# A change to a kernel

A Trainium2 kernel in raw Bass. Each change is traced through the code before it is run; then its result is given, and at the end why.

## The inputs

From the reference program:

~~~python
D_MODEL = 1024
BATCH = 1
SEQ = 512
DEPTH = 1
MEM_LEN = 256
EPS = 1e-6
SSD_HEADS = 16
SSD_HEAD_DIM = 64
SSD_WIDTH = SSD_HEADS * SSD_HEAD_DIM
SSD_GROUPS = 4
SSD_STATE = 128
CONV_WIDTH = 4
SSD_CHUNK = 128
CONV_CH = SSD_WIDTH + 2 * SSD_GROUPS * SSD_STATE
DA_HEADS = 8
DA_HEAD_DIM = 64
DA_V_DIM = 2 * DA_HEAD_DIM
DA_WIDTH = DA_HEADS * DA_V_DIM
Q_BLOCK = 128
NUM_BUCKETS = 32
MAX_DISTANCE = 128
IN_SIZES = (SSD_WIDTH, CONV_CH, SSD_HEADS, DA_WIDTH, DA_WIDTH, DA_WIDTH)
IN_WIDTH = SSD_WIDTH + CONV_CH + SSD_HEADS + 3 * DA_WIDTH
MIX_WIDTH = SSD_WIDTH + DA_WIDTH
CROSS_HEADS = 4
CROSS_HEAD_DIM = D_MODEL // CROSS_HEADS
D_FF = 2816
N_ATTN_HEADS = 8
HEAD_DIM = 64
ATTN_WIDTH = N_ATTN_HEADS * HEAD_DIM
CONV_GROUPS = 8
CONV_WIDTH_2 = 512
CONV_K = 3
D_FF_2 = 4 * D_MODEL
PLE_DIM = 256
SPLIT_SIZES = (ATTN_WIDTH, ATTN_WIDTH, ATTN_WIDTH, CONV_WIDTH_2, CONV_WIDTH_2, CONV_WIDTH_2, D_MODEL, D_MODEL)
D_IN = sum(SPLIT_SIZES)
_drawn_inputs = setup_inputs
def setup_inputs(seed=0):
    out = dict(first_inputs(seed))
    for name, value in second_inputs(seed + 1).items():
        if name != "x":
            out[name + "_2"] = value
    return out
def setup_inputs(seed=0):
    import zlib
    import numpy as np
    out = dict(_drawn_inputs(seed))
    spreads = {}
    factors = {'norm_ffn1_w': 3.701,
     'conv_b': 5.553,
     'd_skip': 5.176,
     'ssd_norm_w': 3.892,
     'subln_w': 4.89,
     'norm_cross_w': 8.0,
     'norm_mem_w': 8.0,
     'norm_ffn2_w': 6.735,
     'g_ple_2': 23.659}
    for name, (base, spread) in spreads.items():
        noise = np.random.default_rng([zlib.crc32(name.encode()), seed]).standard_normal(out[name].shape)
        drawn = base * np.exp(spread * noise) if base else spread * noise
        out[name] = __import__('jax').numpy.asarray(drawn.astype(out[name].dtype))
    for name, factor in factors.items():
        out[name] = (out[name] * factor).astype(out[name].dtype)
    return out
~~~

## The kernel

This version passes the check below. Parts that the changes do not touch are left out, as marked.

~~~python
from contextlib import ExitStack
import numpy as np
import concourse.bass as bass
from concourse import mybir
F32 = mybir.dt.float32
F32R = mybir.dt.float32r
ALU = mybir.AluOpType
ACT = mybir.ActivationFunctionType
AX_X = mybir.AxisListType.X
ds = bass.ds
P = 128
S = 512
TT = S // P
D = 1024
# ... lines 15 to 24 left out
NEG = -3.0e38
MASK = 1.0e30
SH, SHD, SG, SN = 16, 64, 4, 128
GH = SH // SG
# ... lines 29 to 76 left out
def build(nc, wstream, xT, memT, pT, cols_d, rows_d, wdt_d, relb_d, consts_d, onehot_d, pen_d, out):
    ctx = ExitStack()
    with ctx:
        sems = {}
        def sem(name):
            if name not in sems:
                sems[name] = ctx.enter_context(nc.semaphore(name))
            return sems[name]
# ... lines 85 to 102 left out
        def tok(a):
# ... lines 104 to 126 left out
        square = fixed("square", [S])
        rfin_row = fixed("rfin_row", [S])
# ... lines 129 to 137 left out
        rstd_col = fixed("rstd_col", [TT])
# ... lines 139 to 145 left out
        def at(name, kb, shape, dt=F32):
            off = REGION + int(kb * 1024)
            size = int(np.prod(shape)) * 4
            assert off + size <= REGION_END, (name, off + size - REGION_END)
            return nc.alloc_sbuf_tensor_at(name, [P] + shape, dt, offset=off)
        ident, tri_le, ones, flip, neg_ge, neg_ones, tri_lt = (consts[:, i * P:(i + 1) * P] for i in range(7))
# ... lines 152 to 168 left out
        sumsq2 = at("sumsq2", 88, [S])
        square2 = at("square2", 90, [S])
        z_tok = at("z_tok", 0, [TT, D])
        bc = at("bc", 16, [8, S])
        xs_tok = at("xs_tok", 32, [TT, D])
        xs_T = at("xs_T", 48, [8, S])
        conv_in = at("conv_in", 92.5, [S + 3])
        conv_acc = at("conv_acc", 88.5, [S])
        dt_pre = at("dt_pre", 70.5, [TT, SH])
        dt_T = at("dt_T", 64, [S])
        dt_exp = at("dt_exp", 70.75, [TT, SH])
        dt_ln = at("dt_ln", 71, [TT, SH])
        dt = at("dt", 71.25, [TT, SH])
        a_row = at("a_row", 71.5, [SH])
        la = at("la", 71.75, [TT, SH])
        cum = at("cum", 72, [TT, SH])
        ecum = at("ecum", 72.5, [TT, SH])
        to_end = at("to_end", 72.75, [TT, SH])
        e_end = at("e_end", 73, [TT, SH])
        c_dec = at("c_dec", 73.25, [TT, SH])
        cb_m = at("cb_m", 74.5, [2, P])
        b_tok = at("b_tok", 75.5, [2, P])
# ... lines 191 to 196 stand in the diff
        y_a = at("y_a", 92.5, [GH, SHD])
        y_b = at("y_b", 93.5, [GH, SHD])
        y_c = at("y_c", 94.5, [GH, SHD])
        ysq_tmp = at("ysq_tmp", 69, [GH * SHD])
        ys_hi = at("ys_hi", 16, [DC, S], F32R)
        ys_lo = at("ys_lo", 32, [DC, S], F32R)
        q_T = at("q_T", 48, [AH, S])
        k_T = at("k_T", 64, [AH, S])
        v_tok = at("v_tok", 80, [TT, D])
        NB = P * (1 + 2 + 3 + 4)
        def in_gx(name, kb, shape):
            assert kb * 1024 + int(np.prod(shape)) * 4 <= 2 * DC * S * 4
            return nc.alloc_sbuf_tensor_at(name, [P] + shape, F32, offset=GX_HI + int(kb * 1024))
        prob = in_gx("prob", 4, [2, 2, NB])
        w_T = in_gx("w_T", 24, [NB])
        o_sq = in_gx("o_sq", 29, [S])
        lam_tmp = in_gx("lam_tmp", 29, [SHD])
        rsum = in_gx("rsum", 31, [2, 8])
        rrec = in_gx("rrec", 31.125, [2, 8])
        amin = in_gx("amin", 31.25, [2, 8])
        o_root = in_gx("o_root", 31.5, [TT * AH])
        o_rstd = in_gx("o_rstd", 31.625, [TT * AH])
# ... lines 219 to 226 left out
        bias_h = [square, rfin_row]
# ... lines 228 to 257 left out
        cacc = square
# ... lines 259 to 266 left out
        br_b = at("br_b", 90, [S])
        br_m = at("br_m", 92, [S])
        y_o2 = at("y_o2", 0, [DC, S])
        post_sq = at("post_sq", 56, [DC, S])
        early_sq = at("early_sq", 2, [4, HT])
        def post_square(name, idx):
            a, m = divmod(idx, DC)
            return early_sq[:, idx, :] if name == "pmlp" and idx < 4 else post_sq[:, m, tok(a)]
        post_sum = rfin_row
        up_hi = at("up_hi", 16, [HC, S], F32R)
        up_lo = at("up_lo", 48, [HC, S], F32R)
        f_acc = at("f_acc", 80, [DC, S])
        up_t = at("up_t", 0, [S])
        up_a = at("up_a", 2, [S])
        p_T = at("p_T", 4, [2, S])
        p_hi = at("p_hi", 8, [2, S], F32R)
        p_lo = at("p_lo", 12, [2, S], F32R)
        ple_t = at("ple_t", 16, [2, S])
        ple_g = at("ple_g", 20, [2, S])
        PLE_BANK = {0: 2, 1: 3, 2: 4, 3: 5, 4: 3, 5: 4, 6: 5, 7: 0}
        PROJ_BANK = {0: 0, 1: 1, 2: 6, 3: 2, 4: 1, 5: 6, 6: 2, 7: 3}
        PLE_UNIT = {m: UNIT0["ple2a"] + n for m, n in enumerate((0, 1, 2, 3, 6, 7, 9, 10))}
        PROJ_UNIT = {j: UNIT0["ple2a"] + n for j, n in enumerate((4, 5, 8, 11))}
# ... lines 290 to 295 stand in the diff
        unit_lo = sem("unit_lo")
        unit_done = sem("unit_done")
        tile_free = sem("tile_free")
        def wait(eng, s, value):
            if not isinstance(value, int) or value > 0:
                eng.wait_ge(s, value)
        def blocks(eng, n, body, peel=0):
            for i in range(peel):
                body(i)
            if n - peel == 1:
                body(n - 1)
            elif n > peel:
                with eng.Fori(peel, n) as i:
                    body(i)
        SIDE = 28
        KP = KH // 2
        def side_tiles(p, slot):
            n = 2 + 6 * p + 2 * slot
            return tuple(i for i in (n, n + 1) if i < SIDE)
        SIDE_BANK = [1, 0] + [0, 1, 0, 1, 0, 1] + [0, 1, 1, 0, 1, 0] * 3 + [0, 1]
        def side_before(n):
            same = [i for i in range(n) if SIDE_BANK[i] == SIDE_BANK[n]]
            return same[-1] + 1 if same else 0
# ... lines 319 to 333 left out
        def _(pool):
            def split_unit(r, s, parts=4):
                pool.wait_ge(unit_hi, r * RING + (s + 1))
                for q in range(parts):
                    part = slice(q * UNIT // 4, (q + 1) * UNIT // 4)
                    ins = nc.gpsimd.tensor_tensor(w_lo[:, s, part], w_raw[:, s, part], w_hi[:, s, part].bitcast(F32),
                                                  ALU.subtract)
                ins.then_inc(unit_lo, 1)
# ... lines 342 to 345 left out
            def post_sums(name, a, e):
                for idx in range(a, e):
                    h = tok(idx // DC)
# ... lines 349 to 378 left out
        def _(pe):
# ... lines 380 to 385 left out
            def tiles(stage, rhs, chunks, body, peel=0, ready=None, n=S, hooks=(), banks=2, together=1, count=0):
# ... lines 387 to 389 left out
                def block_of(i):
# ... lines 391 to 405 left out
                    for j in range(start, body):
                        T = TILE0[stage] + i * body + j
                        wait(pe, tile_free, T - banks + 1)
# ... lines 409 to 422 left out
            def split_tail(stage, rhs, chunks, hooks):
# ... lines 424 to 426 left out
                for a in range(2):
                    for j in range(count):
# ... lines 429 to 435 left out
                        for k in range(chunks):
# ... lines 437 to 439 left out
                            mm = products(U % RING, k % UC, bank[n % 2][:, 0:HT], [r[:, tok(a)] for r in rhs(k)],
# ... lines 441 to 447 left out
            def group_by_halves(stage, name, hooks):
                at_block = dict(hooks)
                def part(a, k, j):
                    if a == 0 and k == 0:
                        pe.wait_ge(unit_lo, UNIT0[stage] + j + 1)
                    mm = products((UNIT0[stage] + j) % RING, k, bank[2 + j][:, tok(a)],
                                  [r[:, tok(a)] for r in gx(k)], k == 0, k == DC - 1)
# ... lines 455 to 487 left out
            def half_norm(name, summed, a):
                def stat():
                    pe.wait_ge(sem("summed"), sum_count(summed, SQUARES[summed] + 1 - (0 if a else SPLIT["o2" if summed == "o2" else "down_b"][1])))
                    for t in range(2):
                        mm = nc.tensor.matmul(bank[7 - a][:, t:t + 1], sumsq[:, (2 * a + t) * P:(2 * a + t + 1) * P],
                                              ones[:, 0:1], start=True, stop=True)
                    mm.then_inc(norm_sem("stat"), 1)
                def row():
                    pe.wait_ge(norm_sem("col"), norm_count("col", f"{name}{a}", 1))
                    for t in range(2):
                        mm = nc.tensor.matmul(bank[7 - a][:, t * P:(t + 1) * P],
                                              rstd_col[:, 2 * a + t:2 * a + t + 1].to_broadcast([P, P]), ident,
# ... lines 500 to 502 left out
            def token_group(stage, g, lhs, n_tiles, group, order_of=(2, 3, 4, 5), between=None):
                for u in range(4):
                    U = UNIT0[stage] + 4 * g + u
                    pe.wait_ge(unit_lo, U + 1)
                    for t in range(n_tiles):
                        if u == 0 and group:
                            pe.wait_ge(sem("token_free"), group - n_tiles + t + 1)
# ... lines 510 to 520 left out
                    if between:
                        between(4 * g + u)
            def norm_hooks(name, summed, stats=1, together=1):
                def stat():
# ... lines 525 to 532 left out
                    for s in range(stats):
                        src = sumsq2 if s else post_sum if summed in POSTS else sumsq
                        for t in range(TT):
                            mm = nc.tensor.matmul(bank[7][:, s * TT + t:s * TT + t + 1], src[:, t * P:(t + 1) * P],
                                                  ones[:, 0:1], start=True, stop=True)
                    mm.then_inc(norm_sem("stat"), 1)
                def row():
                    pe.wait_ge(norm_sem("col"), norm_count("col", name, 1))
                    for t in range(TT):
                        mm = nc.tensor.matmul(bank[7][:, t * P:(t + 1) * P],
                                              rstd_col[:, t:t + 1].to_broadcast([P, P]), ident, start=True, stop=True)
                    mm.then_inc(norm_sem("row"), 1)
                    if stats == 2:
                        pe.wait_ge(norm_sem("ready"), norm_count("ready", name, 1))
                        for t in range(TT):
                            mm = nc.tensor.matmul(bank[7][:, t * P:(t + 1) * P],
                                                  root_col[:, TT + t:TT + t + 1].to_broadcast([P, P]), ident,
# ... lines 550 to 565 left out
            mm.then_inc(sem("brow_sum"), 1)
            ffn("ffn1", "n_ffn1", "load")
            tiles("xbc", gx, DC, 4, peel=1, ready=gx_ready("ffn1_out"), hooks=norm_hooks("n_mix", "ffn1_out"))
            pe.wait_ge(sem("wdt_lo"), 1)
            for k in range(DC):
                nc.tensor.matmul(bank[6][0:SH, :], wdt_hi[:, k, :], gx_hi[:, k, :], start=(k == 0), stop=False)
                nc.tensor.matmul(bank[6][0:SH, :], wdt_hi[:, k, :], gx_lo[:, k, :], start=False, stop=False)
                mm = nc.tensor.matmul(bank[6][0:SH, :], wdt_lo[:, k, :], gx_hi[:, k, :], start=False,
                                      stop=(k == DC - 1))
            mm.then_inc(sem("dt_mm"), 1)
            def turn_x(j):
                pe.wait_ge(sem("xbc_silu"), j + 1)
                wait(pe, sem("xs_copied"), j - 1)
                for t in range(TT):
                    mm = nc.tensor.transpose(bank[j % 2][:, t * P:(t + 1) * P],
                                             xs_T[:, j, t * P:(t + 1) * P], ident)
                mm.then_inc(sem("xs_turned"), 1)
            def between_z(u):
                if u == 0:
                    pe.wait_ge(tile_free, TILE0["q"])
                    pe.wait_ge(sem("dt_copied"), 1)
                    for t in range(TT):
                        mm = nc.tensor.transpose(bank[6][:, t * SH:(t + 1) * SH], dt_T[0:SH, t * P:(t + 1) * P],
# ... lines 589 to 616 stand in the diff
                if t > 0:
                    wait(pe, sem("cell_done"), n - SG + 1)
                    mm = nc.tensor.matmul(bank[4 + b][:, 2 * P:4 * P], bc[:, SG + g, t * P:(t + 1) * P],
                                          state[:, g, :, :], start=True, stop=True)
                mm = nc.tensor.matmul(bank[6 + b][:, 0:2 * P], b_tok[:, b, :], xdte[:, b, :, :],
                                      start=True, stop=True)
                mm.then_inc(sem("cell_y"), 1)
            def q_half(n):
                c, half = n // 2, n % 2
                if half == 0:
                    pe.wait_ge(unit_lo, UNIT0["q"] + c + 1)
                    pe.wait_ge(tile_free, TILE0["q"] + c)
                for k in range(4 * half, 4 * half + 4):
                    mm = products((UNIT0["q"] + c) % RING, k, bank[0][:, :], gx(k), k == 0, k == DC - 1)
                if half == 1:
                    mm.then_inc(unit_done, 1)
# ... lines 633 to 639 stand in the diff
                    q_half(n)
                if n > 0:
                    ssd_back(n - 1)
            def turn_y(j):
                if j == 0:
                    pe.wait_ge(sem("y_norm"), TT * SG)
                wait(pe, sem("ys_lo"), j - 1)
                for t in range(TT):
                    mm = nc.tensor.transpose(bank[6 + j % 2][:, t * P:(t + 1) * P],
                                             z_tok[:, t, j * P:(j + 1) * P], ident)
                mm.then_inc(sem("ys_turned"), 1)
            pe.wait_ge(tile_free, TILE0["k"])
            tiles("k", gx, DC, 4)
            for g in range(2):
                token_group("v", g, (gx_hi, gx_lo), TT, 8 + 4 * g, between=turn_y)
            pe.wait_ge(sem("token_free"), 16)
            pe.wait_ge(tile_free, TILE0["mix_ssd"])
            def ssd_part(h, ks):
                if ks[0] == 0:
                    pe.wait_ge(unit_lo, UNIT0["mix_ssd"] + h + 1)
                    pe.wait_ge(tile_free, TILE0["mix_ssd"] + h)
                for k in ks:
                    mm = products((UNIT0["mix_ssd"] + h) % RING, k, bank[1][:, :], (ys_hi[:, k, :], ys_lo[:, k, :]),
# ... lines 663 to 665 left out
            def score(h, i, c):
                n = h * 8 + i * 2 + c
                wait(pe, sem("score_read"), n - 2)
# ... lines 669 to 671 left out
            def turn(h):
# ... lines 673 to 676 left out
                for j in range(TT):
                    for i in range(j, TT):
                        base = 2 * P * (j == 3)
                        mm = nc.tensor.transpose(
                            bank[5 + min(j, 2)][:, base + (i - j) * P:base + (i - j + 1) * P],
                            prob[:, h % 2, 0, P * (i * (i + 1) // 2 + j):P * (i * (i + 1) // 2 + j + 1)], ident)
                mm.then_inc(sem("turned"), 1)
            def values(h):
                pe.wait_ge(sem("wT_dve"), 2 * (h + 1))
                pe.wait_ge(sem("wT_act"), h + 1)
                wait(pe, sem("o_nrmd"), h if h < AH - 1 else h - 1)
                wait(pe, sem("o_copied"), h)
# ... lines 689 to 696 left out
            def head_stat(h):
# ... lines 698 to 702 left out
                for t in range(TT):
                    mm = nc.tensor.matmul(bank[STAT_BANK[h]][:, STAT_AT + t:STAT_AT + t + 1],
                                          o_sq[:, t * P:(t + 1) * P], ones[:, 0:1], start=True, stop=True)
                mm.then_inc(sem("o_stat"), 1)
            def head_row(h):
                pe.wait_ge(sem("o_col"), h + 1)
                for t in range(TT):
                    mm = nc.tensor.matmul(bank[ROW_BANK[h]][:, t * P:(t + 1) * P],
                                          o_rstd[:, h * TT + t:h * TT + t + 1].to_broadcast([P, P]), ident,
# ... lines 712 to 760 left out
            def m_stat():
                pe.wait_ge(sem("m_sum"), DC + 1)
                for t in range(MT):
                    mm = nc.tensor.matmul(bank[6][:, t:t + 1], m_sum[:, t * P:(t + 1) * P], ones[:, 0:1],
                                          start=True, stop=True)
                mm.then_inc(sem("m_stat"), 1)
            def m_rows():
                pe.wait_ge(sem("m_col"), 1)
                for t in range(MT):
                    mm = nc.tensor.matmul(bank[6][:, t * P:(t + 1) * P], m_rstd[:, t:t + 1].to_broadcast([P, P]),
                                          ident, start=True, stop=True)
# ... lines 772 to 795 left out
            pe.wait_ge(sem("token_free"), 20)
# ... lines 797 to 803 left out
            def x_score(n):
                hd, i = n // TT, n % TT
                wait(pe, sem("x_exp"), n - 1)
# ... lines 807 to 812 left out
            def x_turn(n):
                hd, i = n // TT, n % TT
                pe.wait_ge(sem("x_prob"), n + 1)
                if i == 0:
                    wait(pe, sem("x_pT"), 2 * hd)
                for kk in range(MT):
                    mm = nc.tensor.transpose(bank[5 + kk][:, i * P:(i + 1) * P],
                                             px[:, n % 4, kk * P:(kk + 1) * P], ident)
                mm.then_inc(sem("x_turned"), 1)
            def x_values(hd):
                pe.wait_ge(sem("x_pT"), 2 * (hd + 1))
                for e in range(2):
                    wait(pe, sem("ox_lo"), 2 * hd + e - 1)
# ... lines 826 to 858 left out
            def stick_z(p):
                wait(pe, sem("w_exp"), 2 * p)
# ... lines 861 to 884 left out
            def stick_values(h):
                pe.wait_ge(sem("w_masked"), h + 1)
                if h % 2 == 0:
                    pe.wait_ge(tile_free, TILE0["conv2"] + side_tiles(h // 2 + 1, 0)[0] + 1)
                    wait(pe, sem("o2_lo"), h // 2)
# ... lines 890 to 897 left out
            pe.wait_ge(sem("token_free"), 24)
# ... lines 899 to 984 left out
        def _(act):
            chain = [0]
            def link(ins):
                chain[0] += 1
                ins.then_inc(sem("act_chain"), 1)
                act.wait_ge(sem("act_chain"), chain[0])
            def round_unit(v, j):
# ... lines 992 to 998 left out
                wait(act, unit_done, v - RING + 1)
                nc.scalar.copy(w_hi[:, j, :], w_raw[:, j, :]).then_inc(unit_hi, 1)
# ... lines 1001 to 1006 left out
            def norm(name, stats=1, width=D):
                act.wait_ge(norm_sem("stat"), norm_count("stat", name, 1))
                if stats == 1:
                    ins = nc.scalar.activation(root_col[:, 0:TT], bank[7][:, 0:TT], ACT.Sqrt, bias=eps_col[:, :],
                                               scale=1.0 / width)
                else:
                    ins = nc.scalar.activation(root_col[:, :], bank[7][:, 0:2 * TT], ACT.Copy, scale=1.0 / width)
                ins.then_inc(norm_sem("root"), 1)
            def next_operand(stage, weight, i, j, m, T, src, src_ready):
                act.wait_ge(src_ready, T)
                act.wait_ge(sem("summed"), sum_count(stage, m + 1))
                nc.scalar.activation(square[:, :], tile_of(src, m), ACT.Square).then_inc(sem("squared"), 1)
# ... lines 1019 to 1035 left out
            def token_evac(stage, g, dst, scale, n_tiles, func, factor, between=None):
                act.wait_ge(*factor)
                for u in range(4):
                    ahead(stage, 0, 4, 4 * g + u)
                    if between:
                        between(4 * g + u)
                act.wait_ge(unit_done, UNIT0[stage] + 4 * g + 4)
                for t in range(n_tiles):
                    nc.scalar.activation(dst[:, t, g * S:(g + 1) * S], bank[2 + t][:, :], func,
                                         scale=scale[:, t:t + 1]).then_inc(sem("token_free"), 1)
            def ffn(name, norm_name, weight, out_peel=0):
                def block_of(i):
                    for j in range(2):
# ... lines 1049 to 1056 left out
                        nc.scalar.activation(ff_silu[:, :], ff_gate[:, :], ACT.Silu).then_inc(sem("ffn_silu"), 1)
# ... lines 1058 to 1060 left out
                        nc.scalar.copy(tile_of(ff_hi, c), ff_act[:, :]).then_inc(sem("ffn_act_hi"), 1)
                blocks(act, FC // 2, block_of, peel=1)
                residual_stage(f"{name}_out", weight, 3) if name == "ffn1" else final_residual()
            def final_residual():
                def block_of(i):
                    for j in range(4):
# ... lines 1067 to 1071 left out
                        nc.scalar.activation(square[:, :], tile_of(x, m), ACT.Square)\
# ... lines 1073 to 1086 left out
            for dst, src in ((consts[:, :], consts_d), (wdt[:, :, :], wdt_d),
                             (rows[:, :], bass.AP(rows_d.tensor, 0, [[0, P], [1, NROWS]]))):
# ... lines 1089 to 1093 left out
            for m in range(DC):
# ... lines 1095 to 1099 left out
                nc.scalar.activation(square[:, :], x[:, m, :], ACT.Square).then_inc(sem("squared"), 1)
# ... lines 1101 to 1103 left out
            nc.scalar.copy(wdt_hi[:, :, :], wdt[:, :, :]).then_inc(sem("wdt_hi"), 1)
            act.wait_ge(sem("brow_out"), 16)
            act.dma_start(bias_t, bass.AP(bias_r.tensor, 0, [[BIAS_W + 1, AH], [0, P], [1, BIAS_W + 1]]))\
               .then_inc(sem("bias_spread"), 16)
            ffn("ffn1", "n_ffn1", "norm_mix_w")
            def xbc(x_part):
                def block_of(i):
                    for j in range(4):
                        c = i * 4 + j
                        ahead("xbc", i, 4, j)
                        if first(i) and j == 0:
                            norm("n_mix")
                        act.wait_ge(sem("xbc_conv"), c * 4 + 4)
                        dst = tile_of(xs_T, c) if x_part else tile_of(bc, c - 8)
                        nc.scalar.activation(dst, conv_acc[:, :], ACT.Silu).then_inc(sem("xbc_silu"), 1)
                return block_of
            for i in range(2):
                xbc(True)(i)
            with act.Fori(2, 4) as i:
                xbc(False)(i)
            z_factor = (norm_sem("col"), norm_count("col", "n_mix", 1))
            token_evac("z", 0, z_tok, rstd_col, TT, ACT.Silu, z_factor)
            act.wait_ge(sem("dt_clamped"), 1)
            link(nc.scalar.activation(dt_exp[:, :, :], dt_exp[:, :, :], ACT.Exp))
# ... lines 1128 to 1152 stand in the diff
                    wait(act, sem("y_squared"), n - 2)
                    nc.scalar.activation(ysq_tmp[:, :], z_tok[:, t, g * 256:(g + 1) * 256], ACT.Square,
                                         accum_out=y_sq[:, n - 2:n - 1]).then_inc(sem("y_squared"), 1)
            act.wait_ge(sem("y_squared"), TT * SG)
            nc.scalar.activation(y_root[:, :], y_sq[:, :], ACT.Sqrt, bias=eps_col[:, :], scale=1.0 / 256)\
              .then_inc(sem("y_rooted"), 1)
            def load_bias(h):
                act.dma_start(bias_h[h % 2][:, :], bass.AP(bias_t.tensor, h * P * (BIAS_W + 1) + P - 1, [[BIAS_W, P], [1, S]]))\
                   .then_inc(sem(f"bias_in{h % 2}"), 16)
            act.wait_ge(sem("summed"), sum_count("ffn1_out", DC + 1))
            act.wait_ge(sem("bias_spread"), 16)
            load_bias(0)
            load_bias(1)
            just_round("k")
            v_factor = (norm_sem("col"), norm_count("col", "n_mix", 1))
            def round_y(j):
                act.wait_ge(sem("ys_turned"), j + 1)
                nc.scalar.activation(ys_hi[:, j, :], bank[6 + j % 2][:, :], ACT.Copy,
                                     scale=col("ssd_norm_w", j)).then_inc(sem("ys_hi"), 1)
            for g in range(2):
                token_evac("v", g, v_tok, rstd_col, TT, ACT.Copy, v_factor, between=round_y)
            act.wait_ge(sem("lam_dots"), 2)
            nc.scalar.activation(lam[:, 2:4], lam[:, 0:2], ACT.Exp).then_inc(sem("lam_exp"), 1)
            def exps(h, n0, n1):
                for n in range(n0, n1):
                    i, c = n // 2, n % 2
                    act.wait_ge(sem("score_read"), h * 8 + n + 1)
                    seg = prob[:, h % 2, c, P * (i * (i + 1) // 2):P * ((i + 1) * (i + 2) // 2)]
                    nc.scalar.activation(seg, seg, ACT.Exp, bias=amin[:, h % 2, c * 4 + i:c * 4 + i + 1], scale=-1.0,
                                         accum_out=rsum[:, h % 2, c * 4 + i:c * 4 + i + 1])\
                      .then_inc(sem("exped"), 1)
            def high(h):
                act.wait_ge(sem("o_nrmd"), h + 1)
                nc.scalar.copy(o_hi[:, h, :], o_nrm[:, h % 2, :]).then_inc(sem("o_hi"), 1)
            for h in range(AH + 1):
                if h < AH:
                    exps(h, 0, 3)
                if h > 0:
                    act.wait_ge(sem("turned"), h)
                    wait(act, sem("o_mm"), h - 1)
                    nc.scalar.copy(w_T[:, 0:S], bank[5][:, :]).then_inc(sem("wT_act"), 1)
# ... lines 1194 to 1203 left out
                if h > 0:
                    act.wait_ge(sem("o_copied"), h)
                    wait(act, sem("o_stat"), h - 1)
# ... lines 1207 to 1221 left out
            for g in range(2):
                token_evac("cv", g, vx, m_rstd, MT, ACT.Copy, (sem("m_col"), 1))
# ... lines 1224 to 1227 left out
            for n in range(XH * TT + 4):
                if n < XH * TT:
                    act.wait_ge(sem("x_min"), n + 1)
                    wait(act, sem("x_turned"), n - 3)
                    nc.scalar.activation(px[:, n % 4, :], bank[2 + n % 2][:, 0:ML], ACT.Exp,
                                         bias=xmin[:, n:n + 1], scale=-1.0, accum_out=xsum[:, n:n + 1])\
                      .then_inc(sem("x_exp"), 1)
                if n > 3 and (n - 4) % TT == TT - 1:
                    for e in range(2):
                        c = 2 * ((n - 4) // TT) + e
                        act.wait_ge(sem("ox_mm"), c + 1)
                        nc.scalar.copy(ox_hi[:, c, :], bank[7 - 3 * e][:, :]).then_inc(sem("ox_hi"), 1)
# ... lines 1240 to 1251 left out
            token_evac("v2", 0, v2_tok, rstd_col, TT, ACT.Copy, (norm_sem("col"), norm_count("col", "n_fin", 1)))
            def side(n):
                ahead("conv2", 0, SIDE, n)
                if n % 3 == 0 and 0 < n <= 12:
                    c = n // 3 - 1
                    act.wait_ge(sem("cv_out"), c + 1)
                    nc.scalar.copy(cv_hi[:, c, :], cacc[:, :]).then_inc(sem("cv_hi"), 1)
            side(0)
            side(1)
            nc.scalar.copy(stick_r[:, :, :], consts[:, 4 * P:6 * P].rearrange("p (a b) -> p a b", a=2))\
              .then_inc(sem("stick_r"), 1)
            for p in range(KP + 1):
                if p < KP:
                    for h in (2 * p, 2 * p + 1):
                        for bk, z in enumerate(by_bank(sp_buf[h % 2])):
                            act.wait_ge(sem("z_clamped"), 3 * h + bk + 1)
                            nc.scalar.activation(z, z, ACT.Exp).then_inc(sem("z_exped"), 1)
# ... lines 1269 to 1273 left out
                if p > 0:
                    act.wait_ge(sem("o2_mm"), 2 * p)
                    nc.scalar.copy(o2_hi[:, p - 1, :], bank[0][:, :]).then_inc(sem("o2_hi"), 1)
                if p < KP:
                    for h in (2 * p, 2 * p + 1):
                        act.wait_ge(sem("sp_masked"), h + 1)
                        wait(act, sem("o2_mm"), h - 1)
                        nc.scalar.copy(sp_hi[h % 2][:, :], sp_buf[h % 2][:, :]).then_inc(sem("sp_hi"), 1)
# ... lines 1282 to 1285 left out
                if p < KP:
                    for h in (2 * p, 2 * p + 1):
                        act.wait_ge(sem("c_mm"), h + 1)
                        for bk in range(3):
                            n = S if bk < 2 else 2 * P
                            ins = nc.scalar.activation(w_buf[h % 2][:, bk * S:bk * S + n],
                                                       bank[2 + 3 * (h % 2) + bk][:, 0:n], ACT.Exp)
                        ins.then_inc(sem("w_exp"), 1)
# ... lines 1294 to 1300 left out
            with act.Fori(0, 2) as i:
                for j in range(4):
# ... lines 1303 to 1305 left out
                    nc.scalar.copy(tile_of(gx_hi, c), br_m[:, :]).then_inc(sem("gx_hi_done"), 1)
            def whole_square(stage, name, src, m):
                act.wait_ge(tile_free, TILE0[stage] + m + 1)
                act.wait_ge(sem("summed"), sum_count(name, m + 1))
                nc.scalar.activation(square[:, :], tile_of(src, m), ACT.Square).then_inc(sem("squared"), 1)
            def half_square(stage, name, src, a, j):
# ... lines 1312 to 1317 left out
                nc.scalar.activation(square[:, 0:HT], src[:, start + j, tok(a)], ACT.Square)\
# ... lines 1319 to 1323 left out
            def post(name, weight, idxs):
                for idx in idxs:
                    a, m = divmod(idx, DC)
                    act.wait_ge(sem(f"{name}_x"), idx + 1)
                    nc.scalar.activation(gx_hi[:, m, tok(a)], x[:, m, tok(a)], ACT.Copy, scale=col(weight, m))\
# ... lines 1329 to 1331 left out
                    nc.scalar.activation(post_square(name, idx), x[:, m, tok(a)], ACT.Square)\
# ... lines 1333 to 1353 left out
            def up_stage(stage, half):
                def block_of(i):
                    for j in range(4):
# ... lines 1357 to 1364 left out
                        nc.scalar.copy(tile_of(up_hi, c), up_a[:, :]).then_inc(sem("up_hi"), 1)
# ... lines 1366 to 1371 left out
            for k in range(2):
                nc.scalar.copy(p_hi[:, k, :], p_T[:, k, :]).then_inc(sem("p_hi"), 1)
# ... lines 1374 to 1397 left out
            for m in range(DC):
                act.wait_ge(tile_free, TILE0["ple2a"] + m + 1)
                wait(act, sem("proj_out"), m - 1)
# ... lines 1401 to 1404 left out
        def _(dve):
            chain = [0]
            def link(ins):
                chain[0] += 1
                ins.then_inc(sem("dve_chain"), 1)
# ... lines 1410 to 1413 left out
            def norm_column(name):
                dve.wait_ge(norm_sem("root"), norm_count("root", name, 1))
                nc.vector.reciprocal(rstd_col[:, :], root_col[:, 0:TT]).then_inc(norm_sem("col"), 1)
# ... lines 1417 to 1422 left out
            def add_square(stage, m):
                dve.wait_ge(sem("squared"), square_count(stage, m + 1))
                dve.wait_ge(sem("summed"), sum_count(stage, m + 1))
                nc.vector.tensor_tensor(sumsq[:, :], sumsq[:, :], square[:, :], ALU.add).then_inc(sem("summed"), 1)
# ... lines 1427 to 1450 left out
            def scaled_tiles(stage, dst, count, scale=None, body=4, row=None, first=0):
                def block_of(i):
                    for j in range(body):
# ... lines 1454 to 1457 left out
                        if scale is None:
                            ins = nc.vector.tensor_tensor(tile_of(dst, c), src, r, ALU.mult)
                        else:
                            ins = nc.vector.scalar_tensor_tensor(out=tile_of(dst, c), in0=src, scalar=scale, in1=r,
                                                                 op0=ALU.mult, op1=ALU.mult)
                        ins.then_inc(tile_free, 1)
# ... lines 1464 to 1530 left out
            def conv_block(i):
                for j in range(4):
# ... lines 1533 to 1536 left out
                    wait(dve, sem("xbc_conv"), c * 4)
# ... lines 1538 to 1540 left out
                    wait(dve, sem("xbc_silu"), c)
# ... lines 1542 to 1548 left out
            blocks(dve, 4, conv_block, peel=1)
            dve.wait_ge(sem("setup_in"), 16 * 3)
            dve.wait_ge(sem("dt_mm"), 1)
            nc.vector.tensor_copy(dt_T[0:SH, :], bank[6][0:SH, :]).then_inc(sem("dt_copied"), 1)
            dve.wait_ge(sem("dt_turned"), 1)
            bias = rows[:, ROWS["dt_bias"]:ROWS["dt_bias"] + SH]
            for t in range(TT):
                ins = nc.vector.scalar_tensor_tensor(out=dt_pre[:, t, :], in0=bank[6][:, t * SH:(t + 1) * SH],
                                                     scalar=rstd_col[:, t:t + 1], in1=bias,
                                                     op0=ALU.mult, op1=ALU.add)
            link(ins)
            nc.vector.tensor_scalar(dt_exp[:, :, :], dt_pre[:, :, :], 40.0, None, ALU.min)\
              .then_inc(sem("dt_clamped"), 1)
            def copy_x(j):
                dve.wait_ge(sem("xs_turned"), j + 1)
                nc.vector.tensor_copy(xs_tok[:, :, j * P:(j + 1) * P],
                                      bank[j % 2][:, :].rearrange("p (t c) -> p t c", t=TT))\
                  .then_inc(sem("xs_copied"), 1)
            for j in range(5):
                copy_x(j)
            dve.wait_ge(sem("dt_lned"), 1)
            dve.wait_ge(sem("a_exp"), 1)
            link(nc.vector.tensor_tensor(dt[:, :, :], dt_ln[:, :, :], dt_pre[:, :, :], ALU.max))
# ... lines 1572 to 1585 stand in the diff
            def cell(buf, t, g):
                return buf[:, t, g * 256:(g + 1) * 256].rearrange("p (r c) -> p r c", r=GH)
            def ssd_front(n):
                t, g, b = n // SG, n % SG, n % 2
                hs = slice(g * GH, (g + 1) * GH)
                dve.wait_ge(sem("cell_a"), n + 1)
# ... lines 1592 to 1598 stand in the diff
                nc.vector.tensor_tensor(mix_m[:, b, :, :], decay[:, b, :, :],
                                        cb_m[:, b, :].unsqueeze(1).to_broadcast([P, GH, P]),
                                        ALU.mult).then_inc(sem("cell_m"), 1)
            def ssd_back(n):
                t, g, b = n // SG, n % SG, n % 2
                hs = slice(g * GH, (g + 1) * GH)
                r4 = lambda ap: ap.rearrange("p (r c) -> p r c", r=GH)
                wait(dve, sem("cell_done"), n)
                skip = rows[:, ROWS["d_skip"] + g * GH:ROWS["d_skip"] + (g + 1) * GH]
                nc.vector.tensor_tensor(y_a[:, :, :], cell(xs_tok, t, g), heads(skip), ALU.mult)\
                  .then_inc(sem("y_step"), 1)
                dve.wait_ge(sem("cell_y"), n + 1)
                dve.wait_ge(sem("y_step"), 4 * n + 1)
                nc.vector.tensor_tensor(y_b[:, :, :], r4(bank[4 + b][:, 0:256]), y_a[:, :, :], ALU.add)\
                  .then_inc(sem("y_step"), 1)
                if t > 0:
                    nc.vector.tensor_tensor(y_c[:, :, :], r4(bank[4 + b][:, 256:512]), heads(ecum[:, t, hs]),
                                            ALU.mult).then_inc(sem("y_step"), 1)
                    dve.wait_ge(sem("y_step"), 4 * n + 3)
                    nc.vector.tensor_tensor(y_b[:, :, :], y_b[:, :, :], y_c[:, :, :], ALU.add)\
                      .then_inc(sem("y_step"), 1)
                    link(nc.vector.tensor_tensor(state[:, g, :, :], state[:, g, :, :], heads(c_dec[:, t, hs]),
                                                 ALU.mult))
# ... lines 1622 to 1626 left out
                z = cell(z_tok, t, g)
                nc.vector.tensor_tensor(z, z, y_b[:, :, :], ALU.mult).then_inc(sem("cell_done"), 1)
            dve.wait_ge(sem("xs_copied"), 8)
            for n in range(TT * SG + 1):
                if n < TT * SG:
# ... lines 1632 to 1642 left out
            def scale_y(n):
                t, g = n // SG, n % SG
                z = z_tok[:, t, g * 256:(g + 1) * 256]
# ... lines 1646 to 1672 left out
            def normed(h):
                dve.wait_ge(sem("o_row"), h + 1)
                wait(dve, sem("o_lo"), h - 1)
# ... lines 1676 to 1682 left out
            def weights_copied(h):
                dve.wait_ge(sem("turned"), h + 1)
                wait(dve, sem("o_mm"), h)
# ... lines 1686 to 1690 left out
            def combine(h, beside=None):
# ... lines 1692 to 1698 left out
                for i in range(TT):
# ... lines 1700 to 1703 left out
                    ins = nc.vector.scalar_tensor_tensor(out=p0, in0=p1, scalar=ratio[:, b, i:i + 1], in1=p0,
                                                         op0=ALU.mult, op1=ALU.add)
                ins.then_inc(sem("diffed"), 1)
# ... lines 1707 to 1767 left out
            for n in range(XH * TT + 5):
                if n > 2 and (n - 3) % TT == TT - 1 and n - 3 < XH * TT:
                    hd = (n - 3) // TT
                    dve.wait_ge(sem("x_turned"), n - 2)
                    wait(dve, sem("ox_mm"), 2 * hd)
# ... lines 1773 to 1798 left out
            nc.vector.tensor_tensor(rstd_col[:, :], fin[:, 24:28], fin[:, 28:32], ALU.mult)\
# ... lines 1800 to 1803 left out
            link(nc.vector.tensor_copy(rfin_row[:, :], bank[7][:, :]))
# ... lines 1805 to 1842 left out
            for p in range(KP + 1):
                pair = (2 * p, 2 * p + 1) if p < KP else ()
                for h in pair:
                    wait(dve, sem("c_mm"), h - 1)
# ... lines 1847 to 1852 left out
                for h in pair:
# ... lines 1854 to 1859 left out
                    for j in range(TT):
                        v = sp_buf[b][:, diag[j]:diag[j] + P]
                        ins = nc.vector.tensor_tensor(v, v, tri_lt, ALU.mult)
                    ins.then_inc(sem("sp_masked"), 1)
                for n in side_tiles(p, 0)[1:]:
                    side(n)
                for h in pair:
                    nc.vector.tensor_tensor(x[:, h, :], x[:, h, :], rfin_row[:, :], ALU.mult).then_inc(sem("x1"), 1)
# ... lines 1868 to 1879 left out
                for h in pair:
                    dve.wait_ge(sem("w_exp"), h + 1)
                    for j in range(TT):
                        w = w_buf[h % 2][:, diag[j]:diag[j] + P]
                        ins = nc.vector.scalar_tensor_tensor(out=w, in0=w, scalar=-NEG, in1=tri_lt, op0=ALU.min,
                                                             op1=ALU.mult)
                    ins.then_inc(sem("w_masked"), 1)
# ... lines 1887 to 1903 left out
            def add_half(name, stage, a, j):
# ... lines 1905 to 1908 left out
                nc.vector.tensor_tensor(sumsq[:, tok(a)], sumsq[:, tok(a)], square[:, 0:HT], ALU.add)\
# ... lines 1910 to 1917 left out
            def half_column(name, a):
                dve.wait_ge(norm_sem("root"), norm_count("root", f"{name}{a}", 1))
                nc.vector.reciprocal(rstd_col[:, 2 * a:2 * a + 2], root_col[:, 2 * a:2 * a + 2])\
                  .then_inc(norm_sem("col"), 1)
            def post(name, norm_name, weight, next_weight, src, idxs):
                def low(idx):
                    a, m = divmod(idx, DC)
                    dve.wait_ge(sem("gx_hi_done"), gx_count(name, idx + 1))
                    nc.vector.scalar_tensor_tensor(out=gx_lo[:, m, tok(a)], in0=x[:, m, tok(a)],
                                                   scalar=col(next_weight, m), in1=gx_hi[:, m, tok(a)].bitcast(F32),
                                                   op0=ALU.mult, op1=ALU.subtract).then_inc(sem("gx_lo_done"), 1)
                for idx in idxs:
# ... lines 1930 to 1933 left out
                    wait(dve, sem(f"{name}_x"), idx)
                    link(nc.vector.scalar_tensor_tensor(out=pn, in0=src[:, m, tok(a)], scalar=col(weight, m), in1=row,
                                                        op0=ALU.mult, op1=ALU.mult))
                    nc.vector.tensor_tensor(x[:, m, tok(a)], pn, x[:, m, tok(a)], ALU.add)\
# ... lines 1938 to 1944 left out
            def o2_half(a, j):
                src, m, freed = half_ready("o2", a, j)
                nc.vector.tensor_copy(y_o2[:, m, tok(a)], src).then_inc(freed, 1)
# ... lines 1948 to 1997 left out
            def down_half(a, j):
                src, m, freed = half_ready("down_b", a, j)
                fm = f_acc[:, m, tok(a)]
# ... lines 2001 to 2050 left out
def _shape_constants():
    i = np.arange(P)
    f = np.float32
    m = [np.eye(P, dtype=f), (i[:, None] <= i[None, :]).astype(f), np.ones((P, P), f), np.eye(P, dtype=f)[::-1],
         -(i[:, None] >= i[None, :]).astype(f), -np.ones((P, P), f), (i[:, None] < i[None, :]).astype(f)]
# ... lines 2056 to 2061 left out
def kernel(**inputs):
# ... lines 2063 to 2110 left out
    for name in list(arrays):
        arrays[name] = np.ascontiguousarray(arrays[name])
        args.append(nc.dram_tensor(name, arrays[name].shape, F32, kind="ExternalInput").ap())
    args.append(nc.dram_tensor("outT", (D, S), F32, kind="ExternalOutput").ap())
# ... lines 2115 to 2117 left out
~~~

## The check

Each version is built for the chip and then run in the instruction-level simulator with its race detector on. The run must end, and the outputs must be finite and agree with the reference within bounds. A version can fail by a data race, a semaphore race, a deadlock, NaN or inf, wrong values, a read of memory that it has not written, or a refusal by the build. The simulator fills memory that was never written with NaN and refuses most reads of bytes that still belong to an earlier tile.

## Change 1, to the kernel above

~~~diff
--- before.py
+++ after.py
@@ -191,6 +191,8 @@
         decay = at("decay", 76.5, [2, GH, P])
         mix_m = at("mix_m", 80.5, [2, GH, P])
         seg = at("seg", 64, [2, GH, P])
+        cum_T = at("cum_T", 64, [TT, P])
+        cum_row = [square, rfin_row]
         state = at("state", 84.5, [SG, GH, SHD])
         xdt = at("xdt", 88.5, [2, GH, SHD])
         xdte = at("xdte", 90.5, [2, GH, SHD])
@@ -290,6 +292,7 @@
         ple_o = at("ple_o", 36, [DC, S])
         bank = [ctx.enter_context(nc.psum_tensor(f"bank{i}", [P, S], F32)) for i in range(8)]
         bias_r = nc.dram_tensor("bias_rows", (AH, BIAS_W + 1), F32, kind="Internal").ap()
+        cum_r = nc.dram_tensor("cum_rows", (TT, SH, P), F32, kind="Internal").ap()
         bias_t = nc.dram_tensor("bias_spread", (AH, P, BIAS_W + 1), F32, kind="Internal").ap()
         unit_raw = [sem(f"unit_raw{i}") for i in range(RING)]
         unit_hi = sem("unit_hi")
@@ -589,28 +592,33 @@
                                                  ident[0:SH, 0:SH])
                     mm.then_inc(sem("dt_turned"), 1)
                 turn_x(u)
+                if u == 6:
+                    pe.wait_ge(sem("la_ready"), 1)
+                    nc.tensor.matmul(bank[7][:, 0:TT * SH], tri_le, la[:, :, :], start=True, stop=True)
+                    nc.tensor.matmul(bank[7][:, TT * SH:2 * TT * SH], ones, la[:, :, :], start=True, stop=True)\
+                      .then_inc(sem("cum_mm"), 1)
+                    for t in range(TT):
+                        mm = nc.tensor.matmul(bank[6][0:SH, t * P:(t + 1) * P], la[:, t, :], tri_le, start=True,
+                                              stop=True)
+                    mm.then_inc(sem("cum_T_mm"), 1)
             for g in range(2):
                 token_group("z", g, (gx_hi, gx_lo), TT, 4 * g, between=between_z)
-            pe.wait_ge(sem("la_ready"), 1)
-            nc.tensor.matmul(bank[7][:, 0:TT * SH], tri_le, la[:, :, :], start=True, stop=True)
-            nc.tensor.matmul(bank[7][:, TT * SH:2 * TT * SH], ones, la[:, :, :], start=True, stop=True)\
-              .then_inc(sem("cum_mm"), 1)
             def ssd_front(n):
                 t, g, b = n // SG, n % SG, n % 2
                 tok = slice(t * P, (t + 1) * P)
-                wait(pe, sem("cell_a_read"), 2 * n)
+                wait(pe, sem("cell_a_read"), n)
+                wait(pe, sem("b_copied"), n - 1)
+                if n < 2:
+                    pe.wait_ge(sem("token_free"), 5 + n)
                 nc.tensor.matmul(bank[1][:, 0:P], bc[:, g, tok], bc[:, SG + g, tok], start=True, stop=True)
-                nc.tensor.transpose(bank[1][:, P:2 * P], bc[:, g, tok], ident).then_inc(sem("cell_a"), 1)
-                wait(pe, sem("decayed"), n - 1)
-                for r in range(GH):
-                    h = g * GH + r
-                    mm = nc.tensor.matmul(bank[2 + b][:, r * P:(r + 1) * P],
-                                          la[:, t, h:h + 1].to_broadcast([P, P]), tri_le, start=True, stop=True)
-                mm.then_inc(sem("cell_b"), 1)
+                nc.tensor.transpose(bank[2 + b][:, 0:P], bc[:, g, tok], ident).then_inc(sem("cell_a"), 1)
             def ssd_back(n):
                 t, g, b = n // SG, n % SG, n % 2
                 pe.wait_ge(sem("cell_m"), n + 1)
+                pe.wait_ge(sem("b_copied"), n + 1)
                 wait(pe, sem("cell_done"), n - 1)
+                if n < 2:
+                    pe.wait_ge(sem("token_free"), 7 + n)
                 for r in range(GH):
                     mm = nc.tensor.matmul(bank[4 + b][:, r * SHD:(r + 1) * SHD], mix_m[:, b, r, :],
                                           xdt[:, b, r, :], start=True, stop=True)
@@ -633,7 +641,7 @@
             pe.wait_ge(sem("xs_copied"), 8)
             pe.wait_ge(sem("xbc_silu"), 16)
             pe.wait_ge(sem("cum_read"), 1)
-            pe.wait_ge(sem("token_free"), 8)
+            pe.wait_ge(sem("cum_T"), 1)
             for n in range(TT * SG + 1):
                 if n < TT * SG:
                     ssd_front(n)
@@ -1128,25 +1136,41 @@
             nc.scalar.activation(dt_ln[:, :, :], dt_exp[:, :, :], ACT.Ln, bias=1.0).then_inc(sem("dt_lned"), 1)
             nc.scalar.activation(a_row[:, :], rows[:, ROWS["a_log"]:ROWS["a_log"] + SH], ACT.Exp)\
               .then_inc(sem("a_exp"), 1)
-            token_evac("z", 1, z_tok, rstd_col, TT, ACT.Silu, z_factor)
-            act.wait_ge(sem("cum_read"), 1)
-            nc.scalar.activation(ecum[:, :, :], cum[:, :, :], ACT.Exp).then_inc(sem("decay_exp"), 1)
-            nc.scalar.activation(e_end[:, :, :], to_end[:, :, :], ACT.Exp).then_inc(sem("decay_exp"), 1)
-            nc.scalar.activation(c_dec[:, :, :], c_dec[:, :, :], ACT.Exp).then_inc(sem("decay_exp"), 1)
+            def load_row(n):
+                t, g, b = n // SG, n % SG, n % 2
+                act.dma_start(cum_row[b][:, :], bass.AP(cum_r.tensor, (t * SH + g * GH) * P, [[0, P], [1, GH * P]]))\
+                   .then_inc(sem(f"cum_in{b}"), 16)
+            def decay_factors(u):
+                if u == 7:
+                    act.wait_ge(sem("cum_T"), 1)
+                    act.dma_start(cum_r.rearrange("t h s -> h t s"), cum_T[0:SH, :, :]).then_inc(sem("cum_out"), 16)
+                    act.wait_ge(sem("cum_read"), 1)
+                    nc.scalar.activation(ecum[:, :, :], cum[:, :, :], ACT.Exp).then_inc(sem("decay_exp"), 1)
+                    nc.scalar.activation(e_end[:, :, :], to_end[:, :, :], ACT.Exp).then_inc(sem("decay_exp"), 1)
+                    nc.scalar.activation(c_dec[:, :, :], c_dec[:, :, :], ACT.Exp).then_inc(sem("decay_exp"), 1)
+                    act.wait_ge(sem("cum_out"), 16)
+                    load_row(0)
+                    load_row(1)
+            token_evac("z", 1, z_tok, rstd_col, TT, ACT.Silu, z_factor, between=decay_factors)
             for n in range(TT * SG + 2):
                 if n < TT * SG:
                     t, g, b = n // SG, n % SG, n % 2
                     if n % 2 == 1:
                         ahead("q", 0, 4, n // 2)
-                    act.wait_ge(sem("cell_b"), n + 1)
+                    act.wait_ge(sem(f"cum_in{b}"), 16 * (n // 2 + 1))
                     wait(act, sem("cell_m"), n - 1)
                     for r in range(GH):
                         h = g * GH + r
-                        ins = nc.scalar.activation(seg[:, b, r, :], bank[2 + b][:, r * P:(r + 1) * P], ACT.Relu,
+                        ins = nc.scalar.activation(seg[:, b, r, :], cum_row[b][:, r * P:(r + 1) * P], ACT.Relu,
                                                    bias=cum[:, t, h:h + 1], scale=-1.0)
                     link(ins)
+                    if n + 2 < TT * SG:
+                        load_row(n + 2)
                     nc.scalar.activation(decay[:, b, :, :], seg[:, b, :, :], ACT.Exp, scale=-1.0)\
                       .then_inc(sem("decayed"), 1)
+                    act.wait_ge(sem("cell_a"), n + 1)
+                    wait(act, sem("cell_y"), n - 1)
+                    nc.scalar.copy(b_tok[:, b, :], bank[2 + b][:, 0:P]).then_inc(sem("b_copied"), 1)
                 if n > 1:
                     t, g = (n - 2) // SG, (n - 2) % SG
                     act.wait_ge(sem("cell_done"), n - 1)
@@ -1572,14 +1596,18 @@
             nc.vector.scalar_tensor_tensor(out=la[:, :, :], in0=dt[:, :, :], scalar=-1.0,
                                            in1=a_row[:, :].unsqueeze(1).to_broadcast([P, TT, SH]),
                                            op0=ALU.mult, op1=ALU.mult).then_inc(sem("la_ready"), 1)
-            for j in range(5, 8):
+            for j in range(5, 7):
                 copy_x(j)
+            dve.wait_ge(sem("cum_T_mm"), 1)
+            nc.vector.tensor_copy(cum_T[0:SH, :, :], bank[6][0:SH, :].rearrange("h (t s) -> h t s", t=TT))\
+              .then_inc(sem("cum_T"), 1)
             dve.wait_ge(sem("cum_mm"), 1)
             r3 = lambda ap: ap.rearrange("p (t h) -> p t h", t=TT)
             link(nc.vector.tensor_copy(cum[:, :, :], r3(bank[7][:, 0:TT * SH])))
             nc.vector.tensor_copy(c_dec[:, :, :], r3(bank[7][:, TT * SH:2 * TT * SH]))
             nc.vector.tensor_tensor(to_end[:, :, :], r3(bank[7][:, TT * SH:2 * TT * SH]), cum[:, :, :],
                                     ALU.subtract).then_inc(sem("cum_read"), 1)
+            copy_x(7)
             dve.wait_ge(sem("decay_exp"), 3)
             def heads(ap):
                 return ap.unsqueeze(2).to_broadcast([P, GH, SHD])
@@ -1592,7 +1620,6 @@
                 wait(dve, sem("cell_y"), n - 1)
                 nc.vector.tensor_tensor(cb_m[:, b, :], bank[1][:, 0:P], tri_le, ALU.mult)\
                   .then_inc(sem("cell_a_read"), 1)
-                nc.vector.tensor_copy(b_tok[:, b, :], bank[1][:, P:2 * P]).then_inc(sem("cell_a_read"), 1)
                 link(nc.vector.tensor_tensor(xdt[:, b, :, :], cell(xs_tok, t, g), heads(dt[:, t, hs]), ALU.mult))
                 nc.vector.tensor_tensor(xdte[:, b, :, :], xdt[:, b, :, :], heads(e_end[:, t, hs]), ALU.mult)
                 dve.wait_ge(sem("decayed"), n + 1)
~~~

### Trace

1. Hunks in order.
 - Buffers: `cum_T` at 64 KiB, 2 KiB long; `cum_row` aliases `square` and `rfin_row`.
 - DRAM: `cum_r`, shape (4, 16, 128).
 - PE: the cum matmuls move into `between_z` at u == 6, with four new matmuls into bank[6][0:16]. `ssd_front` loses the broadcast matmuls and puts the B transpose in bank[2 + b]. New waits are `b_copied` and `token_free` 5 + n and 7 + n.
 - PE before the loop: `token_free` 8 becomes `cum_T` 1.
 - ACT: `load_row`, `decay_factors`, Relu input from `cum_row`, and the `b_tok` copy.
 - DVE: `cum_T` copy, `copy_x(7)` later, `b_tok` copy removed.

2. Bytes at 64 KiB. `dt_T` (64 to 66), `cum_T` (64 to 66) and `seg` (64 to 68) overlap; `xs_T` ends at 64. PE reads `dt_T` at u == 0. DVE waits `dt_turned`, and much later writes `cum_T` after `cum_T_mm`, so those reads are over. The DMA reads `cum_T` after `act.wait_ge(sem("cum_T"), 1)`. `seg` is first written by ACT after `act.wait_ge(sem("cum_out"), 16)`, the full count, which the Trainium skill gives as the sign that a DMA has landed. No overlap is left open.

3. Values. `matmul(bank[6][0:SH, ...], la[:, t, :], tri_le)` gives out[h, s] = sum over i <= s of la[i, t, h]. The old broadcast form gave the same number on every partition. The store maps cum_T[h, t, s] to cum_r[t, h, s], with 16 × 4 × 128 on both sides. `load_row(n)` starts at (t·16 + 4g)·128 and reads 512 contiguous values with a zero partition step. For n = 6 (t = 1, g = 2) that is row 24, heads 8 to 11. For n = 15 it is row 60, ending exactly at 8192 elements. The Relu slice `r * P` then names head g·4 + r. The values match, and every byte of `cum_r` is written first.

4. Does moving the cum matmuls to u == 6 make a cycle? PE waits `la_ready`. DVE gets there after copies 0 to 4, `dt_lned` and `a_exp`. Copies 0 to 4 need turns up to u == 4, which precede u == 6. ACT gives `dt_lned` and `a_exp` before `token_evac("z", 1, ...)`, needing only group 0 and `dt_clamped`. `turn_x(6)` needs `xs_copied` 5, already supplied. `turn_x(7)` needs 6, given by `copy_x(5)`. DVE then does copies 5 and 6, `cum_T`, `cum_read`, and only then `copy_x(7)`, which needs u == 7. ACT's block at u == 7 needs `cum_T` and `cum_read`, both before `copy_x(7)`, and it comes after `ahead(..., 7)`. The body of `ahead` is left out. The new PE wait is met by work ACT issued before group 1, so it adds no edge back from that rounding. No cycle.

5. Banks 6 and 7 at u == 6. Bank 6 held the turned dt; DVE's `dt_pre` reads lead to `la_ready`, on which PE waits. Bank 7 carried the n_mix row; `pe.wait_ge(tile_free, TILE0["q"])` at u == 0 stands after the xbc tiles. The z groups use banks 2 to 5 and the turns use 0 and 1. `ssd_back` writes 6 + b only after `cum_T` and `cum_read`. Closed.

6. Removal of `token_free` 8. Group 1 evacuates bank[2 + t] and brings `token_free` to 5 + t. `ssd_front(0)` and `(1)` write banks 2 and 3 after 5 and 6; `ssd_back(0)` and `(1)` write banks 4 and 5 after 7 and 8. Exact matches. z_tok on DVE: cell 0 waits `cell_y` 1, behind `token_free` 7; cell 1 is behind 8, before g = 2 or later t is read. Bank 1 had `turn_x(7)`; PE waits `xs_copied` 8. Closed.

7. The cell loop's recycled storage. Bank 1: one `cell_a_read` increment per cell now, and PE waits n, so cell n - 1's read is over. Bank 2 + b: `b_copied` n - 1 covers cell n - 2, the last user of that bank. `b_tok[b]`: ACT waits `cell_y` n - 1, which ends `ssd_back(n - 2)`, the last reader; PE reads after `b_copied` n + 1. `cell_a` sits on the transpose, later than the cb matmul; the skill states that matmuls complete in program order, so DVE may read bank 1 on it. `decayed` no longer holds PE, but PE no longer writes what ACT's Relu reads. `seg[b]` and `decay[b]` still have `wait(act, sem("cell_m"), n - 1)`, whose `mix_m` for cell n - 2 waited `decayed` n - 1.

8. Deadlock in the loop. Trip 0: PE front 0 needs only `token_free` 5; ACT has its DMA, makes `decay`, takes `cell_a` 1 and copies. DVE gives `cell_m` 1. PE trip 1: front 1, q_half, then back 0 needs `cell_m` 1 and `b_copied` 1, both available. Middle trip, ACT n = 6: needs `cell_m` 5, `cell_a` 7 and `cell_y` 5, that is back 4. PE does back 4 in trip 5, before front 6; it needs `cell_m` 5, `b_copied` 5 and `cell_done` 3, all from earlier trips. The q units: the old ACT already waited `cell_b` from front n after the same `ahead`, so `cell_a` n + 1 asks for no more of q_half. Trip 16 performs only back 15, needing `b_copied` 16, which ACT's n = 15 supplies. It advances.

9. `cum_row` DMAs. load_row(0) and (1) use separate semaphores. load_row(n + 2) is issued after `cum_in{b}` reached 16·(n//2 + 1) and after `link(ins)`, which waits for the last Relu; ACT is strict FIFO. One DMA per semaphore is in flight, so counts cannot mix. Cells 14 and 15 expect 128, from eight loads each. `load_bias` later overwrites both buffers after those links.

10. Are `square` or `rfin_row` still in use at the first load? DVE's ffn1_out sums read `square`. The n_mix statistic uses that sum, and ACT waits on `norm_sem("stat")` and later `col`. The exact PE wait inside `stat` is left out. The statistic's source is `sumsq`, so its read must follow the sums. `rfin_row` is printed otherwise as post_sum and the final row, both later, and as a bias buffer loaded after the loop and before the k tiles. Nothing printed contradicts the reuse.

11. Legality. ACT and DVE read PSUM; DMA touches SBUF and DRAM only; the 0-step partition source is a source, where repeats are allowed. The 16-partition copy starts at partition 0. About five semaphores are added net; the total cannot be formed.

12. Forecast: a pass. The riskiest access is `load_row` into `square` and `rfin_row`, closed by `link(ins)` for reuse and by the n_mix norm for first use; next is the loss of `token_free` 8, closed by the 5 + n and 7 + n waits. The remaining doubt lies in left-out lines.

Verdict before the run: it passes the check (chance of passing: 86 in 100).

### Result

The version passed the check. It also gave the right result on a Trainium2 chip.

## Why change 1 passed

A near version failed with a data race:

~~~text
PsumBankConflict: PSUM bank conflict (core 0): Activation READ(bank1) and the earlier DVE READ(bank1) both use PSUM bank 1, partitions 0-31, and nothing orders them: the earlier instruction is DVE instruction #240 and engine Activation is only synchronized with DVE instructions through #239.
Prior Instruction I-12089 : DVE TensorTensor wait:S[cell_a]>=1 out=[dt.float32@cb_m_101_set:[[256, 128], [1, 128]]] in=[dt.float32@bank1_set:[[512, 128], [1, 128]], dt.float32@consts_58_set+128:[[896, 128], [1, 128]]] op=AluOpType.mult  update:S[cell_a_read]++1
[cut]
~~~

From that version to this one:

~~~diff
--- before.py
+++ after.py
@@ -608,7 +608,9 @@
                 tok = slice(t * P, (t + 1) * P)
                 wait(pe, sem("cell_a_read"), n)
-                wait(pe, sem("b_copied"), n)
+                wait(pe, sem("b_copied"), n - 1)
+                if n < 2:
+                    pe.wait_ge(sem("token_free"), 5 + n)
                 nc.tensor.matmul(bank[1][:, 0:P], bc[:, g, tok], bc[:, SG + g, tok], start=True, stop=True)
-                nc.tensor.transpose(bank[1][:, P:2 * P], bc[:, g, tok], ident).then_inc(sem("cell_a"), 1)
+                nc.tensor.transpose(bank[2 + b][:, 0:P], bc[:, g, tok], ident).then_inc(sem("cell_a"), 1)
             def ssd_back(n):
                 t, g, b = n // SG, n % SG, n % 2
@@ -1169,5 +1171,5 @@
                     act.wait_ge(sem("cell_a"), n + 1)
                     wait(act, sem("cell_y"), n - 1)
-                    nc.scalar.copy(b_tok[:, b, :], bank[1][:, P:2 * P]).then_inc(sem("b_copied"), 1)
+                    nc.scalar.copy(b_tok[:, b, :], bank[2 + b][:, 0:P]).then_inc(sem("b_copied"), 1)
                 if n > 1:
                     t, g = (n - 2) // SG, (n - 2) % SG
~~~

The place most easily broken was the B transpose once its copy moved from DVE to ACT. In the kernel before the change, DVE read both column ranges used in `bank[1]`, so one engine read that bank there. Now DVE still reads `bank[1][:, 0:P]` for `cb_m`, while ACT copies the transpose. Both go on the same `cell_a` increment and nothing orders them against each other.

The near version kept the transpose in `bank[1][:, P:2 * P]`. Its message names DVE instruction #240, the `cb_m` TensorTensor waiting `S[cell_a]>=1`, against an Activation READ of bank 1. The ACT instruction is cut; it is likely `nc.scalar.copy(b_tok[:, b, :], bank[1][:, P:2 * P])`. The rule is in the message and in the Trainium skill's PSUM page: two engines may not be in one bank and quadrant at once, even for two reads of disjoint columns.

`nc.tensor.transpose(bank[2 + b][:, 0:P], ...)` gives ACT its own bank. That bank held z tile 0 or 1, so `pe.wait_ge(sem("token_free"), 5 + n)` for n < 2 comes with it, and `b_copied` n - 1 suffices for two alternating banks. No chip run of the near version is shown; the skill page reports wrong data from such reads.

The trace in hindsight. The forecast was right. Step 7 comes nearest: it places the transpose in bank 2 + b, the `cb_m` product in bank 1, and closes reuse with `b_copied` n - 1. It never asks whether ACT and DVE could share a bank on one `cell_a`, the hazard of the near version. Step 12 ranks `load_row` riskiest instead. Step 6's 5 to 8 and step 9's 128 recount correctly.

Step 10 rests on left-out lines: the membership of `POSTS`, hence "The statistic's source is `sumsq`", and the PE wait. Step 4 leaves the body of `ahead` unseen, and step 11 could not total the semaphores. The pass settles those doubts for the simulator, and the separate chip run gave the right result.

To carry over. When a PSUM read moves to another engine, check whether the old engine still reads that bank on the same semaphore, even in other columns; if it does, give it another bank and wait for that bank's last reader.
